# A change to a kernel

A Trainium2 kernel in raw Bass. Each change is traced through the code before it is run; then its result is given, and at the end why.

## The inputs

From the reference program:

~~~python
D_MODEL = 1024
BATCH = 1
SEQ = 512
DEPTH = 1
DEC_BATCH = 8
DEC_SEQ = 8
PAST_LEN = 1024
PAGE_SIZE = 128
MIX_WIDTH = D_MODEL
ATTN_WIDTH = MIX_WIDTH // 2
LRU_WIDTH = MIX_WIDTH - ATTN_WIDTH
N_HEADS = 4
V_DIM = ATTN_WIDTH // N_HEADS
QK_DIM = V_DIM // 2
N_LRU_BLOCKS = 8
LRU_BLOCK = LRU_WIDTH // N_LRU_BLOCKS
CONV_W = 4
LRU_C = 8.0
IN_WIDTH = 3 * ATTN_WIDTH + 2 * LRU_WIDTH
N_GROUPS = 4
EXPERTS_PER_GROUP = 8
N_EXPERTS = N_GROUPS * EXPERTS_PER_GROUP
TOP_K = 2
D_EXPERT = D_MODEL // 4
Q_BLOCK = 128
LN_EPS = 1e-5
DEEPNORM_ALPHA = (2 * DEPTH) ** 0.25
DEEPNORM_BETA = (8 * DEPTH) ** -0.25
kernel_name = 'hymba_diffattn_rglru_hmoe_step'
F32 = jnp.float32
~~~

The reference program's inputs, by name, type and shape:

~~~text
x_prompt: float32 [1, 512, 1024]
x_sample: float32 [8, 8, 1024]
cache_k: float32 [1, 80, 128, 4, 128]
cache_v: float32 [1, 80, 128, 4, 128]
state_h: float32 [1, 8, 512]
state_conv: float32 [1, 8, 3, 512]
page_table: int32 [8, 8]
w_in: float32 [1, 1024, 2560]
lambda_q1: float32 [1, 64]
lambda_k1: float32 [1, 64]
lambda_q2: float32 [1, 64]
lambda_k2: float32 [1, 64]
subln_g: float32 [1, 128]
conv_w: float32 [1, 4, 512]
conv_b: float32 [1, 512]
w_rg_a: float32 [1, 8, 64, 64]
b_rg_a: float32 [1, 8, 64]
w_rg_x: float32 [1, 8, 64, 64]
b_rg_x: float32 [1, 8, 64]
lru_lambda: float32 [1, 512]
w_out: float32 [1, 1024, 1024]
ln1_g: float32 [1, 1024]
ln1_b: float32 [1, 1024]
w_group_router: float32 [1, 1024, 4]
b_group_router: float32 [1, 4]
w_expert_router: float32 [1, 1024, 32]
b_expert_router: float32 [1, 32]
w_gate_e: float32 [1, 32, 1024, 256]
w_up_e: float32 [1, 32, 1024, 256]
w_down_e: float32 [1, 32, 256, 1024]
ln2_g: float32 [1, 1024]
ln2_b: float32 [1, 1024]
~~~

## The kernel

This version passes the check below. Parts that the changes do not touch are left out, as marked.

~~~python
from contextlib import ExitStack
# ... lines 2 to 8 stand in the diff
NPG = PAST // PAGE
TS = NB * SD
T = SEQ + TS
NT = (T + P - 1) // P
KD = D // P
NH, W = 4, 512
# ... lines 15 to 19 left out
XLW = XSEG + NB * SSEG
NG, EPG, NE, FE = 4, 8, 32, 256
CAP = 64
RING = 3
PAIR0 = NE // 2
PAIRS = PAIR0 + 9
NPAIR = PAIRS + 1
ROUND0, ROUNDS = PAIR0 // RING, PAIRS // RING
TAB0 = 2 * RING * (ROUND0 - 1)
NEXTRA = 2 * PAIRS - NE
I_PAIRS, I_TAB = 0, 1
# ... lines 31 to 36 stand in the diff
GUW, DW = 2 * KD * FE, 2 * D
TILEW = GUW + DW
A_XT = 0
A_V = 0
A_XL = 4608
A_LRU = A_XL + 4 * XLW + 4
# ... lines 43 to 52 left out
A_MOE = RING * 2 * TILEW
A_X1T = A_MOE
A_QZ = A_QD + NB * NH * 32
A_RT = A_X1T + KD * T
A_X = A_QZ + NH * 2 * SEQ
A_MORE = A_X - 4 * D
# ... lines 59 to 62 left out
def build(nc, A, O):
    es = ExitStack()
    with es:
        def sem(name):
# ... lines 67 to 74 stand in the diff
                n *= d
            v = arena[:, at:at + n]
            if len(dims) == 2:
                v = v.rearrange("p (a b) -> p a b", b=dims[1])
            if len(dims) == 3:
                v = v.rearrange("p (a b c) -> p a b c", b=dims[1], c=dims[2])
            return v
        top = [A_SM]
        def small(*dims):
            n = 1
            for d in dims:
                n *= d
            at = top[0]
            top[0] += n
            assert top[0] <= A_END, top[0]
            return area(at, *dims)
        rtop = [A_RT]
        def rtemp(*dims):
            n = 1
            for d in dims:
                n *= d
            at = rtop[0]
            rtop[0] += n
            assert rtop[0] <= A_X, rtop[0]
            return area(at, *dims)
        xT = area(A_XT, KD, T)
# ... lines 101 to 107 stand in the diff
        vn = area(A_VN, NT, W)
        qz = area(A_QZ, NH, 2, SEQ)
        qd = area(A_QD, NB, NH, 32)
        x = area(A_X, NT, D)
        lng, lnb = area(A_LN, D), area(A_LN + D, D)
# ... lines 113 to 134 left out
        oTr = area(A_STG + 3 * W, NB, 32)
        wout = area(A_WIN, KD, D)
        x1T = area(A_X1T, KD, T)
        xg = [area(A_MOE, D), area(A_MORE, D), area(A_MORE + D, D)]
        xTm = area(A_MOE + D, KD, P)
# ... lines 140 to 146 stand in the diff
        ident = small(P)
        qcur = small(NH, 32)
        prm = small(4, 40)
        ends = small(4, 36)
        cl = small(4, 4)
# ... lines 152 to 155 left out
        mx, sm, rc = small(2, 2, NH), small(2, 2, NH), small(2, 2, NH)
        st = small(12)
        mv = small(NT, 2)
        ss = small(NH)
        coef = small(4)
# ... lines 161 to 175 stand in the diff
        L = rtemp(NT, NG + NE)
        rexp = rtemp(NT, NG + 1)
        gmax, m1, m2 = rtemp(NT), rtemp(NT), rtemp(NT)
        gfirst, efirst = rtemp(NT), rtemp(2, NT)
        goh, oh1, oh2, t8, wi = rtemp(NT, NG), rtemp(NT, EPG), rtemp(NT, EPG), rtemp(NT, EPG), rtemp(NT, EPG)
        ek = rtemp(2 * NT, NE)
        ekx = rtemp(2 * NT, NE)
# ... lines 183 to 197 stand in the diff
        assert RING == 3 and I_PREV < 48 and 2 * T // (CAP + 1) <= NEXTRA
        s_x = [sem(f"x_in{t}") for t in range(NT)]; s_win0 = sem("w_in_first_half"); s_win = [sem(f"w_in{i}") for i in range(2)]
        s_par = sem("params_in"); s_bdin = sem("gate_blocks_in"); s_pt = sem("page_table_in")
# ... lines 201 to 224 left out
        s_x1d = sem("x1_stored"); s_x1t = sem("x1_transposed"); s_x1e = [sem(f"x1T_half{i}") for i in range(2)]
        s_lgt = sem("logits_psum")
        s_ln2 = sem("ln2_params_in")
        s_re = sem("route_exp_in"); s_rx = sem("route_exp"); s_oh = sem("choice_onehots"); s_rk = sem("ranks_psum")
        s_ab = sem("slot_onehots"); s_tab = sem("slot_table_psum"); s_idx = sem("slot_table_ready"); s_xinfo = sem("further_experts"); s_info = sem("routing_done")
        s_wgu = [[sem(f"w_gate_up{i}_{u}") for u in range(2)] for i in range(RING)]
        s_wd = [[sem(f"w_down{i}_{u}") for u in range(2)] for i in range(RING)]
        s_gi = sem("gather_index"); s_gx = [sem(f"rows_gathered{i}") for i in range(RING)]; s_xt = sem("rows_transposed")
# ... lines 233 to 244 stand in the diff
        XL, GL, Q, K_, V_ = 3, 4, 0, 1, 2
        ORDER = [XL, GL, Q, K_, V_]
# ... lines 247 to 256 left out
        def full_rounds(engine, further=0):
            return engine.value_load(info[0:1, I_FULL:I_FULL + 1], min_val=ROUND0, max_val=(PAIRS - further) // RING)
        def moe_size(engine):
            return full_rounds(engine), [engine.value_load(info[0:1, I_REST + n:I_REST + n + 1], min_val=0, max_val=1) for n in range(RING - 1)]
        block = es.enter_context(nc.Block())
        @block.sync
        def _(sp):
            for t in range(NT - 1):
                sp.dma_start(x[:, t, :], A["x_prompt"][0, t * P:(t + 1) * P, :]).then_inc(s_x[t], 16)
            sp.dma_start(x[0:TS, NT - 1, :], A["x_sample"].rearrange("b s d -> (b s) d")).then_inc(s_x[NT - 1], 16)
            for n, c in enumerate(ORDER):
                if n >= 2:
                    sp.wait_ge(s_pj, [4, 8, 20][n - 2])
                src = w_in[:, c * W:(c + 1) * W].rearrange("(k p) n -> p k n", p=P)
                if n == 0:
                    sp.dma_start(win[0][:, 0:KD // 2, :], src[:, 0:KD // 2, :]).then_inc(s_win0, 16)
                    src, at = src[:, KD // 2:, :], KD // 2
                else:
                    at = 0
                sp.dma_start(win[n % 2][:, at:, :], src).then_inc(s_win[n % 2], 16)
            ck = A["cache_k"][0].rearrange("n s h d -> (n s) (h d)")
            n_phys = A["cache_k"].shape[1]
            sp.wait_ge(s_pt, 16)
            def keys(b, u, ready):
                at = [sp.value_load(ptab[0:1, bass.ds(b * NPG + g, 1)], min_val=0, max_val=n_phys - 1) for g in range(NPG)]
                ready()
                for g in range(NPG):
                    sp.dma_start(kpages[u][:, g, :], ck[bass.ds(at[g] * PAGE, PAGE), :]).then_inc(s_kin[u], 16)
            keys(0, 0, lambda: sp.wait_ge(s_pj, 29))
            keys(1, 1, lambda: None)
            with sp.Fori(1, NB // 2) as jb:
                for u in range(2):
                    b = 2 * jb + u
                    def keys_free():
                        sp.wait_ge(s_ktp[1], 4 * b - 4)
                        sp.sem_inc(s_sturn, 1)
                    keys(b, u, keys_free)
            sp.wait_ge(s_ktp[1], 4 * NB)
            sp.dma_start(wout[:, :, :], A["w_out"][0].rearrange("(k p) n -> p k n", p=P)).then_inc(s_wo, 16)
# ... lines 296 to 298 left out
            def load_gate_up(e, at, done):
                sp.dma_start(arena[:, at:at + GUW // 2], wg[bass.ds(e * D, D), :].rearrange("(p k) f -> p (k f)", p=P)).then_inc(done, 16)
                sp.dma_start(arena[:, at + GUW // 2:at + GUW], wu[bass.ds(e * D, D), :].rearrange("(p k) f -> p (k f)", p=P)).then_inc(done, 16)
            def load_down(e, at, done):
                sp.dma_start(area(at, 2, D), wd[bass.ds(e * FE, FE), :].rearrange("(a p) d -> p a d", p=P)).then_inc(done, 16)
            sp.wait_ge(s_cat, 1)
            sp.wait_ge(s_out, 16 * 6)
            sp.wait_ge(s_kout[0], 16 * 3)
            sp.wait_ge(s_kout[1], 16 * 2)
            for slot in range(RING):
                if slot == RING - 1:
                    sp.wait_ge(s_op, NT)
                for u in range(2):
                    at = (2 * slot + u) * TILEW
                    load_gate_up(2 * slot + u, at, s_wgu[slot][u])
                    load_down(2 * slot + u, at + GUW, s_wd[slot][u])
            def next_pair(prev, slot, expert):
                experts = [expert(u) for u in range(2)]
                for u in range(2):
                    sp.wait_ge(s_gu[u], RING * prev + slot + 1)
# ... lines 319 to 325 stand in the diff
                for slot in range(RING):
                    next_pair(prev, slot, lambda u: 2 * RING * (prev + 1) + 2 * slot + u)
            def from_table(prev, slot):
                next_pair(prev, slot, lambda u: sp.value_load(
# ... lines 330 to 342 stand in the diff
                    sp.dma_start(O["y_prompt"][0, t * P:(t + 1) * P, :], x[:, t, :]).then_inc(s_res, 16)
                else:
                    sp.wait_ge(s_last, 1)
                    sp.dma_start(O["y_sample"].rearrange("b s d -> (b s) d"), x[0:TS, t, :]).then_inc(s_res, 16)
            sp.wait_ge(s_res, 16 * NT)
        @block.gpsimd
        def _(q):
# ... lines 350 to 360 left out
            for at, name in ((4, "conv_b"), (7, "lru_lambda")):
                q.dma_start(rows_in[at:at + 1, :], A[name][0:1, :]).then_inc(s_par, 16)
            for at, name in ((5, "b_rg_a"), (6, "b_rg_x")):
                q.dma_start(rows_in[at:at + 1, :], A[name].rearrange("o n b -> o (n b)")).then_inc(s_par, 16)
# ... lines 365 to 371 stand in the diff
                    q.dma_start(bd[u * BLK:(u + 1) * BLK, n, :, u * BLK:(u + 1) * BLK], src[u]).then_inc(s_bdin, 16)
            pool_link(g.memset(qd, 0.0))
# ... lines 374 to 389 left out
            def values(b, u, ready):
                at = [q.value_load(ptab[0:1, bass.ds(b * NPG + g, 1)], min_val=0, max_val=n_phys - 1) for g in range(NPG)]
                ready()
                for g_ in range(NPG):
                    q.dma_start(vpages[u][:, g_, :], cv[bass.ds(at[g_] * PAGE, PAGE), :]).then_inc(s_vin[u], 16)
            for t in range(NT):
                q.wait_ge(s_kc, t + 1)
                if t < NT - 1:
                    dst = O["k_prompt"][0, 0, t * P:(t + 1) * P].rearrange("s h d -> s (h d)")
                else:
                    dst = O["k_sample"][0].rearrange("b s h d -> (b s) (h d)")
                q.dma_start(dst, kstage[0:rows(t), t % 2, :]).then_inc(s_kout[t % 2], 16)
# ... lines 402 to 404 left out
            q.dma_start(O["v_sample"][0].rearrange("b s h d -> (b s) (h d)"), vn[0:TS, NT - 1, :]).then_inc(s_out, 16)
# ... lines 406 to 416 left out
            def query(b):
                q.wait_ge(s_sc, b)
                q.wait_ge(s_cst, 3)
                g.tensor_copy(qcur, qd[:, b, :, :] if isinstance(b, int) else
                              arena[:, bass.ds(A_QD + b * (NH * 32), NH * 32)].rearrange("p (h c) -> p h c", h=NH)).then_inc(s_qc, 1)
# ... lines 422 to 425 left out
            g.affine_select(out=tri, in_=tri, compare_op=ALU.is_gt, fill=0.0, base=0, pattern=[[1, P]], channel_multiplier=-1).then_inc(s_lc, 1)
# ... lines 427 to 430 left out
            with q.Fori(1, NB // 2) as jb:
                for u in range(2):
                    b = 2 * jb + u
                    def values_free():
                        q.wait_ge(s_pvs, b - 1)
                        q.sem_inc(s_turn, 1)
                    values(b, u, values_free)
                    query(b)
            for t in range(NT):
# ... lines 440 to 457 stand in the diff
            for slot in range(1, RING):
                gather(slot, slot)
# ... lines 460 to 481 stand in the diff
                g.tensor_tensor(pw[:, t:t + 1], pw[:, t:t + 1], nhalf[:, 0:1], ALU.pow).then_inc(s_rstd2, 1)
                if t:
# ... lines 484 to 493 left out
        def _(pe):
            mm, tr = nc.tensor.matmul, nc.tensor.transpose
# ... lines 496 to 588 left out
            def values(n):
# ... lines 590 to 593 left out
                for j, h in enumerate(heads):
                    for kt in range(i + 1):
                        at = j * (i + 1) + kt
# ... lines 597 to 651 left out
            def combine(b, u):
# ... lines 653 to 655 left out
                mm(ps[:, 7, 256:288], osm[u], sel, start=True, stop=True).then_inc(s_cmb, 1)
# ... lines 657 to 688 left out
            def squares():
                pe.wait_ge(s_lc, 5)
                pe.wait_ge(s_sq, 1)
                mm(ps[:, 6, 0:NB * 32], ones, oTq.rearrange("p b c -> p (b c)"), start=True, stop=True).then_inc(s_sqm, 1)
# ... lines 693 to 731 left out
                    x1_transpose(t - 1)
            logits(NT - 2)
# ... lines 734 to 745 stand in the diff
                for half in range(2):
                    for kk in range(4):
                        k = 4 * half + kk
                        last = tr(ps[:, 2 + half, kk * P:(kk + 1) * P], xg[slot].rearrange("p (c k) -> p k c", k=KD)[:, k, :], ident)
                    last.then_inc(s_xt, 1)
            rows_transpose(0, 0)
            def pair(r, slot):
# ... lines 753 to 755 left out
                for u in range(2):
                    pe.wait_ge(s_wgu[slot][u], 32 * r + 32)
                    gu = area((2 * slot + u) * TILEW, 2, KD, FE)
                    pe.wait_ge(s_info, 1)
                    for k in range(KD):
                        for fh in range(2):
                            last = mm(ps[fh * 64:fh * 64 + 64, u, 0:256], xTm[:, k, u * CAP:(u + 1) * CAP], gu[:, :, k, fh * P:(fh + 1) * P],
                                      start=k == 0, stop=k == KD - 1)
# ... lines 764 to 787 stand in the diff
            with pe.Fori(1, full) as r:
                for slot in range(RING):
                    pair(r, slot)
            for slot in range(RING - 1):
                with pe.If(rest[slot] > 0):
                    pair(full_rounds(pe, slot + 1), slot)
# ... lines 794 to 800 stand in the diff
                    for k in range(2):
                        last = mm(ps[0:r, 2 * (t % 2) + h, :], diag[0:r, k * NT + t, 0:r], yg[0:r, t, k, h * W:(h + 1) * W], start=k == 0, stop=k == 1)
                last.then_inc(s_yw, 1)
        @block.scalar
        def _(act):
            a = nc.scalar
            def x_half(t, half, dst, src_sem, count, done):
                act.wait_ge(src_sem, count)
                a.copy(dst[:, 4 * half:4 * half + 4, t * P:t * P + rows(t)],
                       ps[:, 4 + half, :].rearrange("p (k c) -> p k c", k=4)[:, :, 0:rows(t)]).then_inc(done, 1)
# ... lines 811 to 819 stand in the diff
            act.dma_start(g08, A["subln_g"][0].unsqueeze(1)).then_inc(s_ln1, 16)
            act.dma_start(lng, A["ln1_g"][0:1, :].to_broadcast([P, D])).then_inc(s_ln1, 16)
            act.dma_start(lnb, A["ln1_b"][0:1, :].to_broadcast([P, D])).then_inc(s_ln1, 16)
# ... lines 823 to 832 left out
            for m in range(8):
                act.wait_ge(s_pj, unit + m + 1)
                b = 2 * ((unit + m) % 2)
                dst = (rg, ig)[m % 2]
# ... lines 837 to 840 left out
            def q_unit(m):
# ... lines 842 to 846 left out
                a.mul(qd[0:64, :, m, 0:SD], ps[0:64, b + 1, SEQ - HALF:HALF].rearrange("p (b s) -> p b s", s=SD), 0.125).then_inc(s_pev[(unit + m) % 2], 1)
# ... lines 848 to 856 left out
            for m in range(4):
                act.wait_ge(s_pj, unit + m + 1)
                b = 2 * ((unit + m) % 2)
                for h in range(2):
                    a.copy(kTn[:, m, h * HALF:(h + 1) * HALF], ps[:, b + h, 0:HALF]).then_inc(s_pev[(unit + m) % 2], 1)
# ... lines 862 to 865 left out
            for t in range(NT):
# ... lines 867 to 869 left out
                if t < NT - 1:
                    a.copy(vn[:, t, :], ps[:, b, :]).then_inc(s_pev[(unit + t) % 2], 2)
                else:
                    for h in range(2):
                        a.copy(vn[0:TS, t, h * W // 2:(h + 1) * W // 2], ps[h * TS:(h + 1) * TS, b + h, 0:W // 2]).then_inc(s_pev[(unit + t) % 2], 1)
# ... lines 875 to 877 left out
                a.copy(kstage[0:rows(t), t % 2, :], ps[0:rows(t), 4 + t % 2, :]).then_inc(s_kc, 1)
# ... lines 879 to 881 left out
            a.copy(ends_out[0:36, :], ps[0:36, 6, :]).then_inc(s_endc, 1)
# ... lines 883 to 897 left out
            def weights_out(n):
# ... lines 899 to 903 left out
                a.copy(wT[n % 2][:, 0:w], ps[:, 4 + n % 2, 0:w]).then_inc(s_wc, 1)
# ... lines 905 to 908 left out
            for n in range(len(STEPS)):
                if n + 1 < len(STEPS):
                    weights_out(n + 1)
                if tile_ended(n, 0) is not None:
# ... lines 913 to 918 left out
                    a.copy(osb[i % 2].rearrange("p h c -> p (h c)"), ps[:, 6, :]).then_inc(s_oc, 1)
# ... lines 920 to 925 left out
            act.dma_start(wr[:, :, NG:NG + NE], A["w_expert_router"][0].rearrange("(k p) g -> p k g", p=P)).then_inc(s_rt, 16)
            act.dma_start(rbias[:, 0:NG], A["b_group_router"][0:1, :].to_broadcast([P, NG])).then_inc(s_rt, 16)
            act.dma_start(rbias[:, NG:NG + NE], A["b_expert_router"][0:1, :].to_broadcast([P, NE])).then_inc(s_rt, 16)
            def probs(b, grp):
# ... lines 930 to 932 left out
                a.copy(pT[:, k0:k1, :], ps[:, 5, 0:(k1 - k0) * P].rearrange("p (k c) -> p k c", c=P)).then_inc(s_pta, 1)
            def keys_out(b, g):
                act.wait_ge(s_ktp[0], 4 * b + g // 2 + 1)
                act.wait_ge(s_sc, b)
                a.copy(kT[:, :, g * P:(g + 1) * P], ps[:, 3, :].rearrange("p (h c) -> p h c", h=NH)).then_inc(s_ktc[0], 1)
# ... lines 938 to 961 left out
            a.activation(oTr, oTr, ACT.Sqrt).then_inc(s_srs, 1)
            def x1_half(t):
# ... lines 964 to 972 stand in the diff
            act.wait_ge(s_re, 1)
            a.activation(rexp, rexp, ACT.Exp).then_inc(s_rx, 1)
            act.wait_ge(s_info, 1)
            full, rest = moe_size(act)
            def x_rows(j):
                act.wait_ge(s_xt, 2 * j + 1)
                act.wait_ge(s_info, 1)
                a.copy(xTm[:, 0:4, :].rearrange("p k c -> p (k c)"), ps[:, 2, :]).then_inc(s_xa, 1)
            x_rows(0)
            def pair(r, slot):
                j = RING * r + slot
                for u in range(2):
# ... lines 985 to 998 stand in the diff
                for slot in range(RING):
                    pair(r, slot)
            for slot in range(RING - 1):
                with act.If(rest[slot] > 0):
# ... lines 1003 to 1009 left out
        def _(dve):
            v = nc.vector
            cnt = [0]
            def link(ins):
                cnt[0] += 1
                ins.then_inc(s_ch, 1)
                dve.wait_ge(s_ch, cnt[0])
            def x_half(t, dst, src_sem, count, done):
                dve.wait_ge(src_sem, count)
                v.tensor_copy(dst[:, 0:4, t * P:t * P + rows(t)],
                              ps[:, 4, :].rearrange("p (k c) -> p k c", k=4)[:, :, 0:rows(t)]).then_inc(done, 1)
# ... lines 1021 to 1033 left out
            for m in range(4):
# ... lines 1035 to 1037 left out
                v.tensor_copy(xl[:, m, 3 + HALF:XSEG], ps[:, b + 1, 0:SEQ - HALF]).then_inc(s_pev[m % 2], 1)
                v.tensor_copy(xl[:, m, XSEG:].rearrange("p (b c) -> p b c", c=SSEG)[:, :, 3:],
                              ps[:, b + 1, SEQ - HALF:HALF].rearrange("p (b s) -> p b s", s=SD)).then_inc(s_pev[m % 2], 1)
# ... lines 1041 to 1049 left out
                dve.sem_inc(s_xc, 1)
# ... lines 1051 to 1062 left out
            dve.sem_inc(s_lam, 1)
# ... lines 1064 to 1079 left out
            dve.sem_inc(s_dc, 1)
            unit = 16
            for m in range(4):
                dve.wait_ge(s_pj, unit + m + 1)
                b = 2 * ((unit + m) % 2)
                v.tensor_scalar(qz[64:P, m, 1, 0:HALF], ps[64:P, b, 0:HALF], 0.125, None, ALU.mult)
                v.tensor_scalar(qz[64:P, m, 1, HALF:SEQ], ps[64:P, b + 1, 0:SEQ - HALF], 0.125, None, ALU.mult)
# ... lines 1087 to 1093 stand in the diff
            link(v.tensor_scalar(th, th, 0.0, None, ALU.max))
            dve.sem_inc(s_m2, 1)
            link(v.tensor_tensor(ig, ig, xc, ALU.mult))
# ... lines 1097 to 1111 left out
            dve.sem_inc(s_ends, 1)
# ... lines 1113 to 1116 left out
            def maxima(n):
# ... lines 1118 to 1124 left out
                dve.sem_inc(s_mxp, 1)
# ... lines 1126 to 1148 left out
            def norm(i):
                dve.wait_ge(s_rs, i + 1)
                v.tensor_tensor(osb[i % 2], osb[i % 2], ss.unsqueeze(2).broadcast_to([P, NH, P]), ALU.mult).then_inc(s_on, 1)
# ... lines 1152 to 1169 left out
            dve.sem_inc(s_dc, 1)
# ... lines 1171 to 1180 left out
            def combined_out(b):
                dve.wait_ge(s_cmb, b + 1)
                dve.wait_ge(s_cst, 3)
                v.tensor_copy(arena[:, bass.ds(A_STG + W + 32 * b, 32)], ps[:, 7, 256:288]).then_inc(s_oct, 1)
            def sample(b, u, first=False, last=False):
# ... lines 1186 to 1188 left out
                v.tensor_tensor(new, new, bigm[:, bass.ds(56 - 8 * b, P)], ALU.add).then_inc(s_msk, 1)
                dve.wait_ge(s_msk, b + 1)
                dve.wait_ge(s_cst, 3)
                v.tensor_reduce(coef[:, u:u + 1], ps[:, 0:3, 0:384], AX.XY, ALU.max, negate=True).then_inc(s_mxs, 1)
# ... lines 1193 to 1231 left out
            dve.sem_inc(s_cat, 1)
# ... lines 1233 to 1241 left out
                v.scalar_tensor_tensor(out=mv[0:r, t, 0:1], in0=mv[0:r, t, 0:1], scalar=-1.0, in1=pw[0:r, t:t + 1], op0=ALU.mult, op1=ALU.mult).then_inc(s_mvn, 1)
            dve.wait_ge(s_lc, 5)
            link(v.tensor_copy(io128f, io128i))
# ... lines 1245 to 1252 stand in the diff
            link(v.tensor_scalar(pairt, io128f[:, 0:NPAIR - 1], 1.0, float(P), ALU.add, ALU.mult))
            link(v.tensor_copy(info[:, I_TAB:I_TAB + NE - TAB0], io128f[:, TAB0:NE]))
            link(v.memset(L, 0.0))
            link(v.memset(pw, 1.0))
            for t in range(NT):
# ... lines 1258 to 1267 left out
                dve.sem_inc(s_opr, 1)
# ... lines 1269 to 1280 left out
            def over(ap, m):
                return ap.unsqueeze(2).broadcast_to([P, ap.shape[1], m])
            def under(ap, n):
                return ap.unsqueeze(1).broadcast_to([P, n, ap.shape[1]])
# ... lines 1285 to 1301 left out
            dve.sem_inc(s_re, 1)
            link(v.tensor_tensor(goh, goh, over(valid, NG), ALU.mult))
            for k, oh in enumerate((oh1, oh2)):
                link(v.tensor_tensor(ek[:, k * NT:(k + 1) * NT, :].rearrange("p t (g e) -> p t g e", g=NG),
                                     goh.unsqueeze(3).broadcast_to([P, NT, NG, EPG]),
# ... lines 1307 to 1359 stand in the diff
            link(v.tensor_scalar(evens, evens, upto[:, NE - 1:NE], None, ALU.is_lt))
            link(v.tensor_reduce(one[:, 0:1], evens, AX.X, ALU.add))
            link(v.tensor_scalar(one[:, 0:1], one[:, 0:1], float(PAIR0), None, ALU.add))
            link(v.tensor_scalar(third[:, 0:ROUNDS - ROUND0], io128f[:, ROUND0 + 1:ROUNDS + 1], float(RING), None, ALU.mult))
# ... lines 1364 to 1372 left out
            dve.sem_inc(s_info, 1)
            pairs = moe_pairs(dve)
            def x_rows(j):
                dve.wait_ge(s_xt, 2 * j + 2)
                dve.wait_ge(s_info, 1)
# ... lines 1378 to 1383 left out
            dve.sem_inc(s_xinfo, 1)
            with dve.Fori(0, pairs) as j:
                for u in range(2):
                    dve.wait_ge(s_sg[u], j + 1)
                    v.tensor_tensor(hid[u], ps[:, u, P:2 * P], sg[u], ALU.mult).then_inc(s_h[u], 1)
                dve.wait_ge(s_ht[0], j + 1)
# ... lines 1390 to 1402 stand in the diff
                r = rows(t)
                dve.wait_ge(s_nrm2, t + 1)
                v.tensor_tensor(x[0:r, t, :], x[0:r, t, :], lng[0:r, :], ALU.mult).then_inc(s_g2, 1)
# ... lines 1406 to 1412 stand in the diff
                    dve.wait_ge(s_yw, t - DVE_SUMS + 1)
                    link(v.scalar_tensor_tensor(out=x[0:r, t, :], in0=x[0:r, t, :], scalar=ALPHA,
# ... lines 1415 to 1423 left out
            v.scalar_tensor_tensor(out=xt, in0=xt, scalar=pw[0:TS, NT - 1:NT], in1=lnb[0:TS, :], op0=ALU.mult, op1=ALU.add).then_inc(s_last, 1)
# ... lines 1425 to 1450 left out
~~~

## The check

Each version is built for the chip and then run in the instruction-level simulator with its race detector on. The run must end, and the outputs must be finite and agree with the reference within bounds. A version can fail by a data race, a semaphore race, a deadlock, NaN or inf, wrong values, a read of memory that it has not written, or a refusal by the build. The simulator fills memory that was never written with NaN and refuses most reads of bytes that still belong to an earlier tile. The race detector takes semaphore waits and drains, with what follows from them, as order. Queue order serves between TensorE's matmuls and transposes, except in the row-tile case below; on another engine it does not order a compute instruction's write after an earlier compute instruction's read, whatever the distance. It also counts as data races, when nothing orders them, two engines on one PSUM bank and 32-partition quadrant, reads included; two matmuls from different row tiles of one tiling mode into one bank and quadrant; and two Pool instructions in which different Q7 cores both read or both write the same 16 partitions, the cores being counted from each operand's start partition. A wait on an engine's compute instruction covers its earlier compute instructions. Most reads of SBUF or PSUM bytes last written under another tensor's name are refused, padding included.

## Change 1, to the kernel above

~~~diff
--- before.py
+++ after.py
@@ -2,7 +2,7 @@
 import concourse.bass as bass
 from concourse import mybir
 F32, I32 = mybir.dt.float32, mybir.dt.int32
-BF16 = mybir.dt.bfloat16
+BF16, F16 = mybir.dt.bfloat16, mybir.dt.float16
 ALU, ACT, AX = mybir.AluOpType, mybir.ActivationFunctionType, mybir.AxisListType
 P = 128
 D, SEQ, NB, SD, PAST, PAGE = 1024, 512, 8, 8, 1024, 128
@@ -31,6 +31,7 @@
 I_FULL = I_TAB + 2 * PAIRS - TAB0
 I_REST, I_PREV = I_FULL + 1, I_FULL + RING
 MOREQ = 8
+SPARE = 2048
 ALPHA, EPS, LRU_C = 2.0 ** 0.25, 1e-5, 8.0
 LAM_INIT = 0.8 - 0.6
 NEG = -1e30
@@ -67,8 +68,8 @@
             return es.enter_context(nc.semaphore(name))
         arena = es.enter_context(nc.sbuf_tensor("arena", [P, A_END], F32))
         ps = es.enter_context(nc.psum_tensor("ps", [P, 8, 512], F32))
-        x1_dram = nc.dram_tensor("x1_rows", (T, D), F32, kind="Internal").ap()
-        y_slots = nc.dram_tensor("y_slots", (PAIRS * P, D), F32, kind="Internal").ap()
+        x1_dram = nc.dram_tensor("x1_rows", (2 * T, D), F32, kind="Internal").ap()
+        y_rows = nc.dram_tensor("y_rows", (2 * T, D), F32, kind="Internal").ap()
         def area(at, *dims):
             n = 1
             for d in dims:
@@ -101,7 +102,6 @@
         win = [area(A_WIN + i * KD * W, KD, W) for i in range(2)]
         xl = area(A_XL, 4, XLW)
         xc, rg, ig, th, hh = [area(A_LRU + i * 4 * T, 4, T) for i in range(5)]
-        zeros = area(A_LRU + 16 * T, D)
         bd = area(A_BD, 2, 4, P)
         cat = area(A_CAT, KD, T)
         kTn = area(A_KN, NH, T)
@@ -140,7 +140,7 @@
         sg = [area(A_MOE + 2 * D + i * P, P) for i in range(2)]
         hid = [area(A_MOE + 2 * D + (2 + i) * P, P) for i in range(2)]
         hT = [area(A_MOE + 2 * D + (4 + i) * P, P) for i in range(2)]
-        ysb = [[area(at + i * W, W) for i in range(2)] for at in (A_MOE + 2 * D + 6 * P, A_MORE + 2 * D, A_MORE + 3 * D)]
+        ysb = [area(at, D) for at in (A_MOE + 2 * D + 6 * P, A_MORE + 2 * D, A_MORE + 3 * D)]
         assert A_MOE + 2 * D + 6 * P + 2 * W <= A_MORE
         yg = area(0, NT, 2, D)
         diag = area(A_MOE, 2 * NT, P)
@@ -161,15 +161,15 @@
         ptab = small(64).bitcast(I32)
         info = small(48).bitcast(I32)
         idx = small(NPAIR).bitcast(I32)
-        icur = small(RING).bitcast(I32)
-        yidx = small(2, NT).bitcast(I32)
+        icur, jcur = small(RING).bitcast(I32), small(RING).bitcast(I32)
         wgt = small(2, NT)
         nhalf = small(NT)
         pw = small(NT)
         wr, rbias = rtemp(KD, NG + NE), rtemp(NG + NE)
         ones, tri = rtemp(P), rtemp(P)
         ones16, tri16 = rtemp(P // 2).bitcast(BF16), rtemp(P // 2).bitcast(BF16)
-        toklo, tokhi = rtemp(NT), rtemp(NT)
+        slotrow = rtemp(2 * NT)
+        exp64, spare64 = rtemp(NE // 2).bitcast(BF16), rtemp(NE)
         counts = rtemp(NT * NE // 2).bitcast(BF16)
         io128i, io128f = rtemp(P).bitcast(I32), rtemp(P)
         toki, tokf, valid = rtemp(NT).bitcast(I32), rtemp(NT), rtemp(NT)
@@ -183,15 +183,16 @@
         ohs, rank = rtemp(NT, NE), rtemp(NT, NE)
         run, more, before, upto = rtemp(NE), rtemp(NE), rtemp(NE), rtemp(NE)
         capt, pairt = rtemp(MOREQ), rtemp(NPAIR - 1)
-        rk, rb, re_, rf, rs = [rtemp(2 * NT) for _ in range(5)]
+        rb, rf, rs = [rtemp(2 * NT) for _ in range(3)]
         one = rtemp(4)
-        posoh = area(A_X1T, NT * P).bitcast(BF16).rearrange("p (n c) -> p n c", c=P)
+        posoh = area(A_X1T, NT * P).bitcast(F16).rearrange("p (n c) -> p n c", c=P)
         at = A_X1T + 2 * NT * P
         assert A_MOE + D <= at
         pairoh = area(at, 2 * NT, NPAIR)
         cmp8 = area(at + 2 * NT * NPAIR, 2 * NT, NPAIR)
         at += 4 * NT * NPAIR
-        pairlo, pairhi = [area(at + i * NT * NPAIR, NT * NPAIR).bitcast(BF16).rearrange("p (n c) -> p n c", c=NPAIR) for i in range(2)]
+        pairrow = area(at, NT * NPAIR).bitcast(F16).rearrange("p (n c) -> p n c", c=NPAIR)
+        assert SPARE >= 2 * T
         at = A_RT - NEXTRA * (NE + 1)
         assert at >= A_MOE + 2 * D + 6 * P + 2 * W
         xsel, xexp = area(at, NEXTRA, NE), area(at + NEXTRA * NE, NEXTRA)
@@ -233,12 +234,13 @@
         s_xa = sem("xTm_half0"); s_xd = sem("xTm_half1")
         s_gu = [sem(f"gate_up{i}") for i in range(2)]; s_sg = [sem(f"silu{i}") for i in range(2)]
         s_h = [sem(f"hidden{i}") for i in range(2)]; s_ht = [sem(f"hidden_T{i}") for i in range(2)]
-        s_hc = [sem(f"hT_ready{i}") for i in range(2)]; s_y = [sem(f"down{i}") for i in range(2)]
-        s_yc = [sem(f"y_copied{i}") for i in range(2)]; s_yd = [sem(f"y_stored{i}") for i in range(RING)]
+        s_hc = [sem(f"hT_ready{i}") for i in range(2)]; s_y = sem("down")
+        s_yc = sem("y_copied"); s_yd = [sem(f"y_stored{i}") for i in range(RING)]
+        s_yi = sem("store_index")
         s_diag = sem("weights_on_diagonals"); s_yw = sem("rows_weighed")
         s_yg = [sem(f"y_gathered{i}") for i in range(NT)]
         s_mv2 = sem("ln2_stats"); s_rstd2 = sem("ln2_rstd"); s_nrm2 = sem("ln2_scaled"); s_g2 = sem("ln2_gained")
-        s_turn = sem("pool_turns"); s_sturn = sem("sync_turns"); s_zero = sem("zeros"); s_fill = sem("spare_slots_filled")
+        s_turn = sem("pool_turns"); s_sturn = sem("sync_turns")
         s_fin = sem("result_ready"); s_last = sem("last_tile_ready"); s_res = sem("result_stored")
         def rows(t):
             return P if t < NT - 1 else TS
@@ -319,7 +321,7 @@
                     sp.sem_inc(s_sturn, 1)
                     load_gate_up(experts[u], (2 * slot + u) * TILEW, s_wgu[slot][u])
                 for u in range(2):
-                    sp.wait_ge(s_y[u], RING * prev + slot + 1)
+                    sp.wait_ge(s_y, RING * prev + slot + 1)
                     sp.sem_inc(s_sturn, 1)
                     load_down(experts[u], (2 * slot + u) * TILEW + GUW, s_wd[slot][u])
             with sp.Fori(0, ROUND0 - 2) as prev:
@@ -330,13 +332,19 @@
                     info[0:1, bass.ds(2 * RING * (prev - (ROUND0 - 2)) + 2 * slot + u + I_TAB, 1)], min_val=0, max_val=NE - 1))
             sp.wait_ge(s_info, 1)
             sp.wait_ge(s_xinfo, 1)
-            _, rest = moe_size(sp)
+            full, rest = moe_size(sp)
             with sp.Fori(ROUND0 - 2, sp.value_load(info[0:1, I_PREV:I_PREV + 1], min_val=ROUND0 - 1, max_val=ROUNDS - 1)) as prev:
                 for slot in range(RING):
                     from_table(prev, slot)
             for slot in range(RING - 1):
                 with sp.If(rest[slot] > 0):
                     from_table(sp.value_load(info[0:1, I_PREV:I_PREV + 1], min_val=ROUND0 - 1, max_val=(PAIRS - slot - 1) // RING - 1), slot)
+            for slot in range(RING):
+                sp.wait_ge(s_yd[slot], 16 * full + 16 * rest[slot] if slot < RING - 1 else 16 * full)
+            sp.sem_inc(s_sturn, 1)
+            for t in range(NT):
+                r = rows(t)
+                sp.dma_start(yg[0:r, t], y_rows.rearrange("(k n) d -> n k d", k=2)[t * P:t * P + r]).then_inc(s_yg[t], 16)
             for t in range(NT):
                 if t < NT - 1:
                     sp.wait_ge(s_fin, t + 1)
@@ -365,7 +373,6 @@
             q.dma_start(rows_in[8:16, :], A["state_h"][0]).then_inc(s_par, 16)
             q.dma_start(rows_in[16:40, :], A["state_conv"][0].rearrange("b j c -> (b j) c")).then_inc(s_par, 16)
             pool_link(g.memset(bd, 0.0))
-            g.memset(zeros, 0.0).then_inc(s_zero, 1)
             for n, name in enumerate(("w_rg_a", "w_rg_x")):
                 src = A[name][0].rearrange("(t u) i j -> u i t j", u=2)
                 for u in range(2):
@@ -440,18 +447,36 @@
                 q.wait_ge(s_mv, t + 1)
                 g.tensor_tensor(pw[:, t:t + 1], pw[:, t:t + 1], nhalf[:, 0:1], ALU.pow).then_inc(s_rstd, 1)
             q.wait_ge(s_idx, 1)
-            q.wait_ge(s_x1d, 16 * NT)
+            q.wait_ge(s_x1d, 32 * NT)
             def gather(slot, j):
-                g.tensor_copy(icur[:, slot:slot + 1], idx[:, bass.ds(j, 1)]).then_inc(s_gi, 1)
-                q.wait_ge(s_gi, j + 1)
+                if isinstance(j, int):
+                    rows_at = idx[:, j:j + 1]
+                else:
+                    g.tensor_copy(icur[:, slot:slot + 1], idx[:, bass.ds(j, 1)]).then_inc(s_gi, 1)
+                    q.wait_ge(s_gi, j + 1 - 2 * RING)
+                    rows_at = icur[:, slot:slot + 1]
                 q.sem_inc(s_turn, 1)
-                q.indirect_dma_start(out=xg[slot], out_offset=None, in_=x1_dram,
-                                     in_offset=bass.IndirectOffsetOnAxis(ap=icur[:, slot:slot + 1], axis=0)).then_inc(s_gx[slot], 16)
+                q.indirect_dma_start(out=xg[slot], out_offset=None, in_=x1_dram, in_offset=bass.IndirectOffsetOnAxis(ap=rows_at, axis=0),
+                                     bounds_check=2 * T - 1, oob_is_err=False).then_inc(s_gx[slot], 16)
             def next_gather(prev, slot):
                 q.wait_ge(s_xt, 2 * (RING * prev + slot) + 2)
                 q.wait_ge(s_gx[slot], 16 * prev + 16)
                 q.wait_ge(s_info, 1)
                 gather(slot, RING * prev + RING + slot)
+            def store(r, slot):
+                j = RING * r + slot
+                q.wait_ge(s_yc, j + 1)
+                if isinstance(j, int):
+                    rows_at = idx[:, j:j + 1]
+                else:
+                    q.wait_ge(s_yd[slot], 16 * r)
+                    q.wait_ge(s_idx, 1)
+                    g.tensor_copy(jcur[:, slot:slot + 1], idx[:, bass.ds(j, 1)]).then_inc(s_yi, 1)
+                    q.wait_ge(s_yi, j + 1 - RING)
+                    rows_at = jcur[:, slot:slot + 1]
+                q.sem_inc(s_turn, 1)
+                q.indirect_dma_start(out=y_rows, out_offset=bass.IndirectOffsetOnAxis(ap=rows_at, axis=0), in_=ysb[slot], in_offset=None,
+                                     bounds_check=2 * T - 1, oob_is_err=False).then_inc(s_yd[slot], 16)
             gather(0, 0)
             q.wait_ge(s_info, 1)
             q.wait_ge(s_xinfo, 1)
@@ -460,22 +485,22 @@
             full, rest = moe_size(q)
             def last_full(further):
                 return q.value_load(info[0:1, I_PREV:I_PREV + 1], min_val=ROUND0 - 1, max_val=(PAIRS - further) // RING - 1)
-            with q.Fori(0, last_full(0)) as prev:
+            for slot in range(RING):
+                next_gather(0, slot)
+                store(0, slot)
+            with q.Fori(1, last_full(0)) as prev:
                 for slot in range(RING):
                     next_gather(prev, slot)
+                    store(prev, slot)
             next_gather(last_full(0), 0)
             for slot in range(1, RING):
                 with q.If(rest[slot - 1] > 0):
                     next_gather(last_full(slot), slot)
-            q.wait_ge(s_fill, 16 * (PAIRS - PAIR0))
             for slot in range(RING):
-                q.wait_ge(s_yd[slot], 64 * full + 64 * rest[slot] if slot < RING - 1 else 64 * full)
-            q.sem_inc(s_turn, 1)
-            for t in range(NT):
-                r = rows(t)
-                for k in range(2):
-                    q.indirect_dma_start(out=yg[0:r, t, k, :], out_offset=None, in_=y_slots,
-                                         in_offset=bass.IndirectOffsetOnAxis(ap=yidx[0:r, k, t:t + 1], axis=0)).then_inc(s_yg[t], 16)
+                store(last_full(0), slot)
+            for slot in range(RING - 1):
+                with q.If(rest[slot] > 0):
+                    store(full_rounds(q, slot + 1), slot)
             for t in range(NT):
                 r = rows(t)
                 q.wait_ge(s_mv2, t + 1)
@@ -734,12 +759,20 @@
             x1_transpose(NT - 1)
             logits(NT - 1)
             pe.wait_ge(s_oh, 1)
-            mm(ps[:, 0, 0:NT * NE], tri16, counts, start=True, stop=True)
-            mm(ps[:, 1, 0:NT * NE], ones16, counts, start=True, stop=True).then_inc(s_rk, 1)
+            for t in range(NT):
+                mm(ps[:, 1, 0:NE], ones16, counts[:, t * NE:(t + 1) * NE], start=t == 0, stop=t == NT - 1)
+            for b in (0, 3):
+                mm(ps[:, b, 0:NT * NE], tri16, counts, start=True, stop=False)
+                for t in range(1, NT):
+                    last = mm(ps[:, b, t * NE:NT * NE], ones16, counts[:, 0:(NT - t) * NE], start=False, stop=b == 0 and t == NT - 1)
+                if b == 0:
+                    last.then_inc(s_rk, 1)
+            for t in range(NT):
+                last = mm(ps[:, 3, t * NE:(t + 1) * NE], ones16[0:1, :], exp64[0:1, :], start=False, stop=t == NT - 1)
+            last.then_inc(s_rk, 1)
             for n in range(2 * NT):
                 pe.wait_ge(s_ab, n // NT + 1)
-                mm(ps[:, 2, 0:NPAIR], posoh[:, n, :], pairlo[:, n, :], start=n == 0, stop=False)
-                last = mm(ps[:, 2, 0:NPAIR], posoh[:, n, :], pairhi[:, n, :], start=False, stop=n == 2 * NT - 1)
+                last = mm(ps[:, 2, 0:NPAIR], posoh[:, n, :], pairrow[:, n, :], start=n == 0, stop=n == 2 * NT - 1)
             last.then_inc(s_tab, 1)
             def rows_transpose(r, slot):
                 pe.wait_ge(s_gx[slot], 16 * r + 16)
@@ -764,24 +797,23 @@
                     last.then_inc(s_gu[u], 1)
                 def hidden_transpose(u):
                     pe.wait_ge(s_h[u], j + 1)
-                    tr(ps[:, 4, u * P:(u + 1) * P], hid[u], ident).then_inc(s_ht[u], 1)
-                def down(u):
+                    tr(ps[:, (4, 7)[u], 0:P], hid[u], ident).then_inc(s_ht[u], 1)
+                hidden_transpose(0)
+                rows_transpose(r if slot < RING - 1 else r + 1, (slot + 1) % RING)
+                hidden_transpose(1)
+                for u in range(2):
                     pe.wait_ge(s_hc[u], j + 1)
                     pe.wait_ge(s_wd[slot][u], 16 * r + 16)
-                    dn = area((2 * slot + u) * TILEW + GUW, 2, D)
-                    if not (isinstance(j, int) and j == 0):
-                        pe.wait_ge(s_yc[u], j)
-                    pe.wait_ge(s_info, 1)
-                    for fh in range(2):
-                        for dh in range(2):
-                            last = mm(ps[dh * 64:dh * 64 + 64, 5 + u, :], hT[u][:, fh * CAP:(fh + 1) * CAP], dn[:, fh, dh * W:(dh + 1) * W],
+                dn = [area((2 * slot + u) * TILEW + GUW, 2, D) for u in range(2)]
+                if not (isinstance(j, int) and j == 0):
+                    pe.wait_ge(s_yc, j)
+                pe.wait_ge(s_info, 1)
+                for fh in range(2):
+                    for dh in range(2):
+                        for u in range(2):
+                            last = mm(ps[u * 64:u * 64 + 64, 5 + dh, :], hT[u][:, fh * CAP:(fh + 1) * CAP], dn[u][:, fh, dh * W:(dh + 1) * W],
                                       start=fh == 0, stop=fh == 1)
-                    last.then_inc(s_y[u], 1)
-                hidden_transpose(0)
-                rows_transpose(r if slot < RING - 1 else r + 1, (slot + 1) % RING)
-                down(0)
-                hidden_transpose(1)
-                down(1)
+                last.then_inc(s_y, 1)
             for slot in range(RING):
                 pair(0, slot)
             full, rest = moe_size(pe)
@@ -794,7 +826,7 @@
             pe.wait_ge(s_diag, 1)
             for t in range(DVE_SUMS, NT):
                 r = rows(t)
-                pe.wait_ge(s_yg[t], 32)
+                pe.wait_ge(s_yg[t], 16)
                 if t >= DVE_SUMS + 2:
                     pe.wait_ge(s_mv2, t - 1)
                 for h in range(2):
@@ -811,9 +843,6 @@
             for t in range(NT):
                 x_half(t, 1, xT, s_xtp, 2 * t + 2, s_xe[1])
             act.wait_ge(s_win[1], 16)
-            act.wait_ge(s_zero, 1)
-            for n in range(PAIR0, PAIRS):
-                act.dma_start(y_slots[n * P:(n + 1) * P, :], zeros).then_inc(s_fill, 16)
             act.dma_start(ptab[0:1, 0:NB * NPG], A["page_table"].rearrange("b n -> (b n)").unsqueeze(0)).then_inc(s_pt, 16)
             for n, name in enumerate(("lambda_q1", "lambda_k1", "lambda_q2", "lambda_k2")):
                 act.dma_start(lamv[:, n, :], A[name][0:1, :].to_broadcast([P, BLK])).then_inc(s_ln1, 16)
@@ -964,9 +993,11 @@
                 x_half(t, 1, x1T, s_x1t, 2 * t + 2, s_x1e[1])
             for t in range(1, NT):
                 x1_half(t - 1)
-                act.dma_start(x1_dram[(t - 1) * P:t * P, :], x[:, t - 1, :]).then_inc(s_x1d, 16)
+                for k in range(2):
+                    act.dma_start(x1_dram[k * T + (t - 1) * P:k * T + t * P, :], x[:, t - 1, :]).then_inc(s_x1d, 16)
             act.wait_ge(s_x1, NT)
-            act.dma_start(x1_dram[SEQ:T, :], x[0:TS, NT - 1, :]).then_inc(s_x1d, 16)
+            for k in range(2):
+                act.dma_start(x1_dram[k * T + SEQ:k * T + T, :], x[0:TS, NT - 1, :]).then_inc(s_x1d, 16)
             x1_half(NT - 1)
             act.dma_start(lng, A["ln2_g"][0:1, :].to_broadcast([P, D])).then_inc(s_ln2, 16)
             act.dma_start(lnb, A["ln2_b"][0:1, :].to_broadcast([P, D])).then_inc(s_ln2, 16)
@@ -985,14 +1016,11 @@
                     act.wait_ge(s_gu[u], j + 1)
                     a.activation(sg[u], ps[:, u, 0:P], ACT.Silu).then_inc(s_sg[u], 1)
                 x_rows(j + 1)
-                for u in range(2):
-                    act.wait_ge(s_y[u], j + 1)
-                    if not isinstance(r, int):
-                        act.wait_ge(s_yd[slot], 64 * r)
-                    a.copy(ysb[slot][u], ps[:, 5 + u, :]).then_inc(s_yc[u], 1)
-                    act.wait_ge(s_yc[u], j + 1)
-                    for dh in range(2):
-                        act.dma_start(y_slots[bass.ds((2 * j + u) * CAP, CAP), dh * W:(dh + 1) * W], ysb[slot][u][dh * 64:dh * 64 + 64, :]).then_inc(s_yd[slot], 16)
+                act.wait_ge(s_y, j + 1)
+                if not isinstance(r, int):
+                    act.wait_ge(s_yd[slot], 16 * r)
+                act.wait_ge(s_info, 1)
+                a.copy(ysb[slot], ps[:, 5:7, :].rearrange("p a b -> p (a b)")).then_inc(s_yc, 1)
             for slot in range(RING):
                 pair(0, slot)
             with act.Fori(1, full) as r:
@@ -1087,7 +1115,6 @@
                 v.tensor_scalar(qd[64:P, :, m, SD:2 * SD], ps[64:P, b + 1, SEQ - HALF:HALF].rearrange("p (b s) -> p b s", s=SD),
                                 0.125, None, ALU.mult).then_inc(s_pev[(unit + m) % 2], 1)
             dve.wait_ge(s_th, 8)
-            dve.wait_ge(s_fill, 16 * (PAIRS - PAIR0))
             link(v.tensor_scalar(hh, th, -1.0, 1.0, ALU.mult, ALU.add))
             link(v.reciprocal(hh, hh))
             link(v.scalar_tensor_tensor(out=th, in0=th, scalar=-2.0, in1=hh, op0=ALU.mult, op1=ALU.mult))
@@ -1245,8 +1272,10 @@
             link(v.tensor_copy(tokf, toki))
             link(v.tensor_scalar(valid, tokf, float(T), None, ALU.is_lt))
             link(v.tensor_tensor(tokf, tokf, valid, ALU.mult))
-            link(v.tensor_scalar(toklo, valid, tokf[:, 0:1], None, ALU.mult))
-            link(v.tensor_tensor(tokhi, tokf, toklo, ALU.subtract))
+            for k in range(2):
+                link(v.tensor_scalar(slotrow[:, k * NT:(k + 1) * NT], tokf, -1.0, float(SPARE - k * T), ALU.mult, ALU.add))
+            link(v.tensor_scalar(exp64, io128f[:, 0:NE], float(CAP), None, ALU.mult))
+            link(v.tensor_scalar(spare64, io128f[:, 0:NE], -float(CAP), float(CAP * (NE - 1)), ALU.mult, ALU.add))
             v.tensor_copy(ones16, ones)
             v.tensor_copy(tri16, tri)
             link(v.tensor_scalar(capt, io128f[:, 0:MOREQ], 1.0, float(CAP), ALU.add, ALU.mult))
@@ -1307,53 +1336,36 @@
                                      oh.unsqueeze(2).broadcast_to([P, NT, NG, EPG]), ALU.mult))
             link(v.tensor_tensor(counts.rearrange("p (t e) -> p t e", e=NE), ek[:, 0:NT, :], ek[:, NT:, :], ALU.add))
             dve.sem_inc(s_oh, 1)
-            link(v.tensor_scalar(gfirst, gfirst, 1000.0, float(EPG), ALU.add, ALU.mult))
-            link(v.scalar_tensor_tensor(out=re_.rearrange("p (k t) -> p k t", k=2), in0=efirst, scalar=1000.0,
-                                        in1=gfirst.unsqueeze(1).broadcast_to([P, 2, NT]), op0=ALU.add, op1=ALU.add))
             dve.wait_ge(s_rk, 1)
-            tot = ps[:, 1, 0:NT * NE].rearrange("p (t e) -> p t e", e=NE)
-            link(v.tensor_copy(rank, ps[:, 0, 0:NT * NE].rearrange("p (t e) -> p t e", e=NE)))
-            link(v.tensor_copy(run, tot[:, 0, :]))
-            for t in range(1, NT):
-                link(v.tensor_tensor(rank[:, t, :], rank[:, t, :], run, ALU.add))
-                link(v.tensor_tensor(run, run, tot[:, t, :], ALU.add))
             full = cmp8.rearrange("p a b -> p (a b)")[:, 0:NE * MOREQ].rearrange("p (e n) -> p e n", n=MOREQ)
-            link(v.tensor_tensor(full, over(run, MOREQ), under(capt, NE), ALU.is_gt))
+            link(v.tensor_tensor(full, over(ps[:, 1, 0:NE], MOREQ), under(capt, NE), ALU.is_gt))
             link(v.tensor_reduce(more, full, AX.X, ALU.add))
-            link(v.tensor_scalar(run, run, 0.0, 1.0, ALU.mult, ALU.add))
+            link(v.tensor_scalar(run, more, 0.0, 1.0, ALU.mult, ALU.add))
             link(v.tensor_tensor_scan(upto, run, more, 0.0, ALU.mult, ALU.add))
             link(v.tensor_tensor(before, upto, more, ALU.subtract))
-            tables = (rk, rank.unsqueeze(1).broadcast_to([P, 2, NT, NE])), \
-                (rb, before.unsqueeze(1).unsqueeze(1).broadcast_to([P, 2, NT, NE]))
-            for dst, table in tables:
-                link(v.tensor_tensor(ekx.rearrange("p (k t) e -> p k t e", k=2), ek.rearrange("p (k t) e -> p k t e", k=2), table, ALU.mult))
-                link(v.tensor_reduce(dst, ekx, AX.X, ALU.add))
-            link(v.tensor_tensor(cmp8[:, :, 0:MOREQ], over(rk, MOREQ), under(capt, 2 * NT), ALU.is_ge))
-            link(v.tensor_reduce(rf, cmp8[:, :, 0:MOREQ], AX.X, ALU.add))
-            link(v.tensor_tensor(rb, rb, rf, ALU.add))
-            link(v.scalar_tensor_tensor(out=rb, in0=rb, scalar=float(NE - 1), in1=re_, op0=ALU.add, op1=ALU.subtract))
-            link(v.scalar_tensor_tensor(out=rb, in0=rf, scalar=1.0, in1=rb, op0=ALU.is_ge, op1=ALU.mult))
-            link(v.tensor_tensor(rb, rb, re_, ALU.add))
-            link(v.tensor_tensor(rb, rb, rf, ALU.subtract))
-            link(v.scalar_tensor_tensor(out=rs, in0=rb, scalar=float(CAP), in1=rk, op0=ALU.mult, op1=ALU.add))
+            link(v.scalar_tensor_tensor(out=before, in0=before, scalar=float(CAP), in1=spare64, op0=ALU.mult, op1=ALU.add))
+            ranked = ps[:, 0, 0:NT * NE].rearrange("p (t e) -> p t e", e=NE)
+            link(v.scalar_tensor_tensor(out=rank, in0=ranked, scalar=CAP - 0.5, in1=under(before, NT), op0=ALU.is_gt, op1=ALU.mult))
+            dve.wait_ge(s_rk, 2)
+            link(v.tensor_tensor(rank, rank, ps[:, 3, 0:NT * NE].rearrange("p (t e) -> p t e", e=NE), ALU.add))
+            link(v.tensor_tensor(ekx.rearrange("p (k t) e -> p k t e", k=2), ek.rearrange("p (k t) e -> p k t e", k=2),
+                                 rank.unsqueeze(1).broadcast_to([P, 2, NT, NE]), ALU.mult))
+            link(v.tensor_reduce(rs, ekx, AX.X, ALU.add))
             link(v.tensor_tensor(cmp8[:, :, 0:NPAIR - 1], over(rs, NPAIR - 1), under(pairt, 2 * NT), ALU.is_ge))
             link(v.tensor_reduce(rf, cmp8[:, :, 0:NPAIR - 1], AX.X, ALU.add))
+            link(v.tensor_tensor(pairoh, under(io128f[:, 0:NPAIR], 2 * NT), over(rf, NPAIR), ALU.is_equal))
+            link(v.tensor_tensor(pairrow, pairoh, over(slotrow, NPAIR), ALU.mult))
             link(v.scalar_tensor_tensor(out=rb, in0=rf, scalar=-float(P), in1=rs, op0=ALU.mult, op1=ALU.add))
-            link(v.tensor_tensor(pairoh, under(io128f[:, 0:NPAIR], 2 * NT), over(rf, NPAIR), ALU.is_equal))
-            for dst, tok in ((pairlo, toklo), (pairhi, tokhi)):
-                link(v.tensor_tensor(dst.rearrange("p (k t) c -> p k t c", k=2), pairoh.rearrange("p (k t) c -> p k t c", k=2),
-                                     tok.unsqueeze(1).unsqueeze(3).broadcast_to([P, 2, NT, NPAIR]), ALU.mult))
             for k in range(2):
                 v.tensor_tensor(posoh[:, k * NT:(k + 1) * NT, :], under(io128f, NT), over(rb[:, k * NT:(k + 1) * NT], P), ALU.is_equal).then_inc(s_ab, 1)
             dve.wait_ge(s_tab, 1)
-            v.tensor_copy(idx, ps[:, 2, 0:NPAIR]).then_inc(s_idx, 1)
+            v.tensor_scalar(idx, ps[:, 2, 0:NPAIR], -1.0, float(SPARE), ALU.mult, ALU.add).then_inc(s_idx, 1)
             dve.wait_ge(s_rx, 1)
             link(v.tensor_reduce(m1, rexp[:, :, 0:NG], AX.X, ALU.add))
             link(v.tensor_scalar(m2, rexp[:, :, NG], 1.0, None, ALU.add))
             link(v.tensor_tensor(m1, m1, m2, ALU.mult))
             link(v.reciprocal(wgt[:, 0, :], m1))
             link(v.tensor_tensor(wgt[:, 1, :], wgt[:, 0, :], rexp[:, :, NG], ALU.mult))
-            link(v.tensor_copy(yidx.rearrange("p k t -> p (k t)"), rs))
             size = cmp8.rearrange("p a b -> p (a b)")
             evens, third = size[:, 0:PAIRS - PAIR0], size[:, 16:20]
             link(v.tensor_scalar(evens, io128f[:, 0:PAIRS - PAIR0], 2.0, None, ALU.mult))
@@ -1390,13 +1402,13 @@
                 v.tensor_copy(hT[0], ps[:, 4, 0:P]).then_inc(s_hc[0], 1)
                 x_rows(j + 1)
                 dve.wait_ge(s_ht[1], j + 1)
-                v.tensor_copy(hT[1], ps[:, 4, P:2 * P]).then_inc(s_hc[1], 1)
-            dve.wait_ge(s_y[1], pairs)
+                v.tensor_copy(hT[1], ps[:, 7, 0:P]).then_inc(s_hc[1], 1)
+            dve.wait_ge(s_y, pairs)
             dve.wait_ge(s_xa, pairs + 1)
             for n in range(2 * NT):
                 last = v.tensor_scalar(diag[:, n, :], ident, wgt[:, n // NT, n % NT:n % NT + 1], None, ALU.mult)
             last.then_inc(s_diag, 1)
-            dve.wait_ge(s_x1d, 16 * NT)
+            dve.wait_ge(s_x1d, 32 * NT)
             dve.wait_ge(s_ln2, 32)
             link(v.tensor_scalar(x[:, 0:DVE_SUMS, :], x[:, 0:DVE_SUMS, :], ALPHA, None, ALU.mult))
             def close(t):
@@ -1406,7 +1418,7 @@
             for t in range(NT):
                 r = rows(t)
                 if t < DVE_SUMS:
-                    dve.wait_ge(s_yg[t], 32)
+                    dve.wait_ge(s_yg[t], 16)
                     for k in range(2):
                         link(v.scalar_tensor_tensor(out=x[:, t, :], in0=yg[:, t, k, :], scalar=wgt[:, k, t:t + 1], in1=x[:, t, :], op0=ALU.mult, op1=ALU.add))
                 else:
~~~

### Trace

1. The hunks, in order:
   - F16 is added. SPARE = 2048 is added.
   - `x1_dram` doubles to 2T = 1152 rows. `y_slots` becomes `y_rows`, also 1152 rows.
   - `zeros` goes. `ysb` becomes one D-wide tile per slot.
   - `yidx` goes and `jcur` comes. `slotrow`, `exp64` and `spare64` replace `toklo`/`tokhi`; `rk` and `re_` go.
   - `posoh` becomes fp16. `pairrow` replaces `pairlo`/`pairhi`.
   - `s_y` and `s_yc` become single; `s_yi` is new; `s_zero` and `s_fill` go.
   - SP waits on `s_y`, later on `s_yd`, and loads `yg`.
   - Pool gathers and scatters with `bounds_check`.
   - PE forms ranks in banks 0 and 3, totals in bank 1 and the table in bank 2. Hidden transposes use banks 4 and 7, down products banks 5 and 6.
   - ACT stores x1 twice and copies `ysb` once.
   - DVE computes slots more briefly, and `idx = 2048 - table`.

2. Sizes. T = 576, NT = 5, NPAIR = 26. `posoh` holds 10*128 fp16 in 640 words. `pairrow` holds 10*26 fp16 in 130 words. `ysb[0]` starts at A_MOE+2D+6P and is 1024 wide, the same 2W as before. `ysb[1]` and `ysb[2]` are A_MORE+2D and +3D, ending at A_X. All fit.

3. Rank matmuls. Bank 0 opens with tri16 over all 160 columns, then ones16 with t = 1..4 adds the earlier tiles' counts: tile 4 receives counts 3, 2, 1, 0 in turn. Bank 1 sums the five tiles into 32 columns. Bank 3 repeats bank 0 and adds 64*e from a one-row operand. `exp64` is linked on DVE before `s_oh`, so it is written. PE writes bank 3 while DVE reads banks 0 and 1, and DVE waits `s_rk` >= 2 before bank 3. Each bank has one start, so no second `first_mm` clears an open group.

4. Does the one-row matmul collide as a second row tile? It differs from the 128-row matmuls in tiling mode, and the stated race is between row tiles of one mode. That suspicion closes.

5. Down products. u = 0 writes partitions 0-63 and u = 1 partitions 64-127 of banks 5 and 6. The zero region is bank x written quadrants, by the Trainium skill's PSUM page, so interleaved starts at fh = 0 do not clear one another. The single `s_y` comes after all eight matmuls. ACT's copy reads banks 5-6, and PE waits `s_yc` >= j before rewriting. Partition order 64u+i matches the pair's 128 slots.

6. Semaphores of the ring. Round 0 gathers use `idx` directly. Stores: round 1, slot 0 gives j = 3 and `s_yi` >= 1. `s_yc` >= j+1 precedes each scatter. ACT waits `s_yd` >= 16r before refilling `ysb`. The final SP waits are 16*full plus 16*rest, matching one scatter of 16 per round. No deadlock appears here.

7. Can the `yg` load hit live weights? `yg` is words 0-10239, inside slots 0 and 1. SP reaches it after all stores, which follow the `s_yc` of every pair and so the PE reads. SP's own weight loads were consumed by PE waits before those pairs. Ordered.

8. fp16 values: `slotrow` for a real token is 2048 - kT - tok, from 2048 down to 897. Every integer up to 2048 is exact in fp16. The product with a one-hot of a single contributor gives an exact table entry, and `idx = 2048 - entry = kT + tok`. An empty slot gets 2048, above the bound 1151, and is skipped by both gather and scatter.

9. What do the 64 padding tokens contribute? They are t = 4, partitions 64-127. `link(v.tensor_tensor(tokf, tokf, valid, ALU.mult))` makes their tokf 0. Then `slotrow = tokf * -1 + (SPARE - k*T)` is 2048 for k = 0 and 1472 for k = 1. It is not zero. The removed code had `toklo` and `tokhi` equal to 0 for these tokens.

10. Which slot do they land in? `goh` is multiplied by `valid`, so `ek` is 0 for them. `ekx = ek * rank` is 0 and `rs` = 0. `pairt` starts at 128, so `rf` = 0. `pairoh` compares `io128f[:, 0:NPAIR]` with 0 and is 1 in column 0. `rb = -128*0 + 0` = 0, so `posoh` is 1 at position 0. Nothing between these lines multiplies by `valid` again.

11. The PE sum over n = 4 and n = 9 therefore adds at partition 0, column 0 of bank 2: 64*2048 + 64*1472 = 131072 + 94208 = 225280. The real occupant adds at most 2048. `idx[0, 0]` = 2048 - 225280 - entry, about -224000.

12. Is slot 0 a real slot? `tri` keeps column > partition, an exclusive prefix, so ranks begin at 0. `exp64` is 0 for expert 0, so its first choice has rs = 0. With 1152 choices over 32 experts, expert 0 is almost surely used. That choice owns `idx[0, 0]`.

13. Consequence. `gather(0, 0)` uses the negative row directly. Either it is an address before `x1_dram`, or an unsigned test against 1151 skips it. In the skipped case `store(0, 0)` skips it too, and this choice's row of `y_rows` has no writer, since the old zero fill of `y_slots` is gone and each row has exactly one slot. SP's load into `yg` then reads DRAM never written, filled with NaN. The Trainium skill does not say how a negative index is tested.

14. Stale rows in `xg` for truly empty slots: `xg[0]` overlays `posoh` and x1T, finite when read as fp32. The other areas' extents rest on lines left out, so no finding rests on them.

15. Forecast. The padding tokens corrupt table slot 0 on every schedule. What is met first is an out-of-bounds row access, or otherwise a read of the `y_rows` row nobody wrote. That read could be reported as NaN instead, which is the nearest alternative. No earlier race or stall was found in the printed lines.

Verdict before the run: it reads memory that it has not written, or goes out of bounds (chance of passing: 7 in 100).

### Result

The version produced NaN or inf.

~~~text
NonfiniteError: y_rows has 1024 nan elements, 0.390625%
~~~

## Trying a fix

Steps 9 to 13 found this. The 1024 NaN elements are one D-wide row of `y_rows`; 0.390625% is 1/256, the share of one row in a full tile's `yg` load of 2*128 rows. That row lost its writer when padding corrupted `idx[0, 0]`. `slotrow` must be 0 for padding.

~~~diff
--- before.py
+++ after.py
@@ -1274,5 +1274,5 @@
             link(v.tensor_tensor(tokf, tokf, valid, ALU.mult))
             for k in range(2):
-                link(v.tensor_scalar(slotrow[:, k * NT:(k + 1) * NT], tokf, -1.0, float(SPARE - k * T), ALU.mult, ALU.add))
+                link(v.scalar_tensor_tensor(out=slotrow[:, k * NT:(k + 1) * NT], in0=valid, scalar=float(SPARE - k * T), in1=tokf, op0=ALU.mult, op1=ALU.subtract))
             link(v.tensor_scalar(exp64, io128f[:, 0:NE], float(CAP), None, ALU.mult))
             link(v.tensor_scalar(spare64, io128f[:, 0:NE], -float(CAP), float(CAP * (NE - 1)), ALU.mult, ALU.add))
~~~

`slotrow` becomes `valid * (SPARE - k * T) - tokf`: unchanged for real tokens, and 0 for padding because `tokf` is already masked. `idx[0, 0]` then names its occupant, and every one of the 1152 rows gets a store. The number of linked instructions, the space and the semaphores stay the same. The remaining risk is a second fault in the final sums or result stores, which the NaN stop may have hidden; the printed waits there look complete. Chance of passing: 88 in 100.

The patched version ran through, but was refused by a rule of the check.

~~~text
negative_wait: it waits on a semaphore against a negative constant, or a register that may be negative, for which a chip waits for ever: leave such a wait out: ['Pool_tmp_2337', 'Pool_tmp_2377', 'Pool_tmp_2451', 'Pool_tmp_2483', 'Pool_tmp_2547', 'Pool_tmp_2583']
~~~

### A second try, on top of the first

The run shows that the first fault is gone: the patched version ran through, and a rule that the NaN stop had hidden now refuses it. The message names six Pool registers; which waits own them is inferred. Of the printed Pool waits, `j + 1 - 2 * RING` in `gather` and `j + 1 - RING` in `store` both reduce to 3*n + slot - 2, n being `prev` or `r`. After the loop n comes from `value_load`. If the rule takes 0 as its least value, slots 0 and 1 give -2 and -1: twice in `next_gather`, twice in `store(last_full(0), slot)`, twice in the last stores, six in all. The change set this off by not counting the direct rounds. A repair can count them, so that both waits become `j + 1`, while the copies still precede their DMAs.

~~~diff
--- before.py
+++ after.py
@@ -451,8 +451,9 @@
             def gather(slot, j):
                 if isinstance(j, int):
+                    q.sem_inc(s_gi, 1)
                     rows_at = idx[:, j:j + 1]
                 else:
                     g.tensor_copy(icur[:, slot:slot + 1], idx[:, bass.ds(j, 1)]).then_inc(s_gi, 1)
-                    q.wait_ge(s_gi, j + 1 - 2 * RING)
+                    q.wait_ge(s_gi, j + 1)
                     rows_at = icur[:, slot:slot + 1]
                 q.sem_inc(s_turn, 1)
@@ -468,4 +469,5 @@
                 q.wait_ge(s_yc, j + 1)
                 if isinstance(j, int):
+                    q.sem_inc(s_yi, 1)
                     rows_at = idx[:, j:j + 1]
                 else:
@@ -473,5 +475,5 @@
                     q.wait_ge(s_idx, 1)
                     g.tensor_copy(jcur[:, slot:slot + 1], idx[:, bass.ds(j, 1)]).then_inc(s_yi, 1)
-                    q.wait_ge(s_yi, j + 1 - RING)
+                    q.wait_ge(s_yi, j + 1)
                     rows_at = jcur[:, slot:slot + 1]
                 q.sem_inc(s_turn, 1)
~~~

The direct branches run for gathers 0 to 5 and stores 0 to 2, so six and three increments stand before the first copies, whose waits ask for 7 and 4. Every later wait is at least 1 and still counts its own copy. All increments come from Pool in program order, and each copy's wait precedes the next copy. The new risk is how the checker orders `sem_inc` against these waits; other printed uses of it suggest that it is accepted. Chance of passing: 88 in 100.

The patched version passed the check.

The run confirms the two patches together; no chip ran them. The padding payload is now 0, so the fault is cured with no order added and no part of the change given up. The second patch by itself cures nothing that a chip would meet and only quiets the check. The semaphore edits raise count and target alike: the real waits after the loop were already at least 3*4 - 2 = 10, since `min_val` is `ROUND0 - 1` = 4 or more. That the six registers belong to those waits stays inferred.

## Why change 1 failed

The deciding rule is the code's own arithmetic: in the new table 0 alone means "empty", while the payload of a padding lane is `SPARE - k * T`, and the one-hots of such a lane still select position 0 of pair 0. Before the change `toklo` and `tokhi` were both 0 there, and pair 0 was stored to `y_slots` whole in every run; the zero fill covered only the pairs from `PAIR0` on.

The skip of the negative index is likely, inferred from the result. A chip would be harmed too: expert 0's first choice loses its row whichever way the negative index is treated (not run).

The second refusal follows a rule of the check: no wait may take a register that may be negative, since a chip waits for ever on a negative value. By the inference above, the subtracted `2 * RING` and `RING` left that open to the check, although the values that this kernel loads keep the waits positive. The kernel above waited for `s_gi` at `j + 1`, without a subtraction.

The trace in hindsight. The cause was right and steps 9 to 13 decided it, but the ranking was not: step 15 put "an out-of-bounds row access" or a never-written read first, while the report was NaN, its nearest alternative.

Step 7 is imprecise in "inside slots 0 and 1". `yg` takes 5*2*1024 = 10240 words, and slot 0 alone takes 2*6144 = 12288, so it lies in slot 0. The ordering argument is not affected.

Step 6 worked out the first waits of the loop, which are positive, but did not ask what the check can prove of `j + 1 - 2 * RING` and `j + 1 - RING` once a loaded value stands in `j`; the patched version counts the direct rounds instead.

Step 13 left the negative index open; the single NaN row points to a skip in the simulator. Its reason "since the old zero fill of `y_slots` is gone" is false for this row: that fill began at pair `PAIR0` and never covered slot 0. The row has no writer because its one scatter was skipped. Step 12's use of expert 0 was a guess, which the message supports. Step 14 is wrong that the extents of `xg[1]` and `xg[2]` rest on lines left out: `NH * 2 * SEQ` is 4096 = 4*D, so `A_MORE` equals `A_QZ` and both overlay `qz`; only what was last written there may depend on lines left out. The finding does not use it. The one-row matmul of step 4 also stands in the patched version, which passed.

To carry over. When a one-hot table's payload is changed so that 0 means "empty", compute the payload of masked padding lanes as well, since they still select an entry. When results are scattered by row, every row depends on its one scatter. Where some rounds skip a counted step, a wait target that subtracts them from a register must be shown never to be negative; counting those rounds as well avoids the subtraction.
